# A change to a kernel

A Trainium2 kernel in raw Bass. Each change is traced through the code before it is run; then its result is given, and at the end why.

## The inputs

From the reference program:

~~~python
D_MODEL = 1024
BATCH = 1
SEQ = 256
DEPTH = 2
GRID_W = 64
CTX_LEN = 256
HEAD_DIM = 64
ROPE_THETA = 10000.0
Q_BLOCK = 128
EPS = 1e-6
B_WIDTH = D_MODEL // 4
B_GROUPS = 4
B_GROUP_DIM = B_WIDTH // B_GROUPS
POOL_WINDOWS = (2, 4, 8, 16)
A_WIDTH = D_MODEL - B_WIDTH
A_Q_HEADS = A_WIDTH // HEAD_DIM
A_KV_HEADS = A_Q_HEADS // 3
A_GROUP = A_Q_HEADS // A_KV_HEADS
A_KV_WIDTH = A_KV_HEADS * HEAD_DIM
A_IN_WIDTH = A_WIDTH + 2 * A_KV_WIDTH + B_WIDTH
D_CH = D_MODEL // 4
C_QK_DIM = HEAD_DIM
C_V_DIM = 2 * HEAD_DIM
C_WIDTH = D_MODEL - D_CH
C_HEADS = C_WIDTH // C_V_DIM
CONV_WIDTH = 31
C_IN_WIDTH = 3 * C_WIDTH + 2 * D_CH
FFN_HIDDEN = -(-8 * D_MODEL // (3 * 256)) * 256
ALPHA = (2.0 * DEPTH) ** 0.25
BETA = (8.0 * DEPTH) ** -0.25
F32 = jnp.float32
N_MEM = 256
N_MIXERS = 2
D_MIX = D_MODEL
ML_HEADS = 4
ML_HEAD_DIM = 192
ML_WIDTH = ML_HEADS * ML_HEAD_DIM
ML_CHUNK = 64
RG_WIDTH = 768
RG_BLOCKS = 8
RG_BLOCK_DIM = RG_WIDTH // RG_BLOCKS
RG_CONV = 4
RG_C = 8.0
def setup_inputs(seed=0):
    out = dict(first_inputs(seed))
    for name, value in second_inputs(seed + 1).items():
        if name != "x":
            out[name + "_2"] = value
    return out
def setup_inputs(seed=0):
    import zlib
    import numpy as np
    out = dict(_drawn_inputs(seed))
    spreads = {}
    factors = {'ab_q_gain': 8.0,
     'ab_k_gain': 8.0,
     'ab_pool_scale': 8.0,
     'cd_lambda_q1': 4.581,
     'cd_lambda_k1': 8.0,
     'cd_lambda_q2': 8.0,
     'cd_lambda_k2': 8.0,
     'cd_subln_gain': 8.0,
     'cd_conv_b': 8.0,
     'cd_conv_ln_g': 8.0,
     'cd_conv_ln_b': 8.0,
     'ada_b': 4.349,
     'mlstm_norm_g_2': 8.0,
     'rglru_conv_b_2': 7.358,
     'rglru_b_a_2': 22.698,
     'rglru_b_x_2': 8.0,
     'ln1_b_2': 3.363,
     'peer_w_q_2': 7.512,
     'peer_subkeys_2': 7.503,
     'peer_u_2': 8.0,
     'peer_v_2': 7.542,
     'ln2_b_2': 3.558}
    for name, (base, spread) in spreads.items():
        noise = np.random.default_rng([zlib.crc32(name.encode()), seed]).standard_normal(out[name].shape)
        drawn = base * np.exp(spread * noise) if base else spread * noise
        out[name] = __import__('jax').numpy.asarray(drawn.astype(out[name].dtype))
    for name, factor in factors.items():
        out[name] = (out[name] * factor).astype(out[name].dtype)
    return out
~~~

## The kernel

This version passes the check below. Parts that the changes do not touch are left out, as marked.

~~~python
import math
from contextlib import ExitStack
import numpy as np
import concourse.bass as bass
from concourse import mybir
ALU = mybir.AluOpType
ACT = mybir.ActivationFunctionType
F32 = mybir.dt.float32
F32R = mybir.dt.float32r
BF16 = mybir.dt.bfloat16
U32 = mybir.dt.uint32
AX_X = mybir.AxisListType.X
P = 128
D = 1024
T = 256
KD = D // P
DEPTH = 2
HD = 64
# ... lines 19 to 28 left out
RB = 96
NRB = 8
RG_C = 8.0
MH = 4
MDH = 192
# ... lines 34 to 37 left out
ROOT_MIN = 2.0 ** -115
R = 6
SPLIT = 3
QUARTER = D // 4
PHASES = 3
CTX, LAT = 0, 1
Q_ORDER = [0, 3, 1, 4, 2, 5, 6, 9, 7, 10, 8, 11]
def const_layout():
    at, off = {}, 0
# ... lines 47 to 49 left out
        at[name] = (off, off + n)
# ... lines 51 to 53 left out
    at, off = {}, 0
# ... lines 55 to 61 left out
        at[name] = (off, off + n)
# ... lines 63 to 86 left out
HALVES = [slice(0, HD), slice(HD, P)]
# ... lines 88 to 107 left out
READ, WRITE = 12, 16
# ... lines 109 to 111 left out
    blocks, at = [], ADA_FIRST[l]
    for n in range(n_products):
        blocks.append((f"project{l}", tensor, 1, n))
        for _ in range(ADA_AFTER[l][n]):
# ... lines 116 to 119 left out
    runs, at = [], ADA_BESIDE_FIRST[l]
    for n in ADA_BESIDE[l]:
        for _ in range(n):
# ... lines 123 to 139 left out
    return range(*done)
WEIGHTS = [("ada0", "ada0", 2 * KD, 0)] + project_weights(0, "ab_in", 12) + beside_weights(0) + [
# ... lines 142 to 148 stand in the diff
    return weight_blocks(tensor) + (QUERIES if tensor.startswith("peer") else 0)
def weight_blocks(tensor):
    return TILES[tensor.rstrip("01")]
def first_block(stage):
    total = 0
    for name, tensor, n, *_ in WEIGHTS:
        if name == stage:
            return total
        total += blocks_of(tensor, n)
    raise KeyError(stage)
# ... lines 159 to 170 left out
def split_before(stage):
    total = 0
    for name, tensor, n, *lo in WEIGHTS:
        if name == stage:
            return total
        if tensor in ("cd_in",):
            total += lo[0] in split_tiles(int(name[-1]))
# ... lines 178 to 184 stand in the diff
    def __init__(self, eng, sem):
        self.eng, self.sem, self.n = eng, sem, 0
# ... lines 187 to 192 left out
        self.at = 0
    def steps(self, eng, n, unit, step, phases=2):
        per = math.lcm(R // math.gcd(R, unit), phases)
        if self.at == 0 and n > per:
            self.steps(eng, per, unit, step, phases)
            self.steps(eng, n - per, unit, lambda i, par, b: step(i + per, par, b), phases)
            return
        turns = n // per
        if turns < 2:
            turns = 0
        base = self.at
        def blocks(k, it):
            out = []
            for b in range(unit):
                s = base + k * unit + b
                out.append((s % R, s // R + it * (per * unit // R), s + it * (per * unit), s % SPLIT))
            return out
        if turns:
            with eng.Fori(0, turns) as it:
                for k in range(per):
                    step(it * per + k, k % phases, blocks(k, it))
        for i in range(turns * per, n):
            step(i, i % phases, blocks(i, 0))
        self.at += n * unit
def program(nc, a, out, spread_rows):
    ctx = ExitStack()
    with ctx:
        def sb(name, shape, dt=F32):
            return ctx.enter_context(nc.sbuf_tensor(name, shape, dt))
        def sem(name):
            return ctx.enter_context(nc.semaphore(name))
        C_AT, C_N = const_layout()
# ... lines 225 to 235 left out
        cols = sb("cols", [P, 128])
        neg_lam = sb("neg_lam", [P, 1])
        eps_col = sb("eps_col", [P, 3])
# ... lines 239 to 241 left out
        h_split = sb("h_split", [P, PHASES, 2, T], F32R)
        ps = ctx.enter_context(nc.psum_tensor("ps", [P, 8, 512], F32))
        wide = ps[:, 0:4, :].rearrange("p b (c n) -> p (b c) n", c=2)
        wide_from = {0: wide, 4: ps[:, 4:8, :].rearrange("p b (c n) -> p (b c) n", c=2)}
        pair = ps[:, 4:6, :]
        single = ps[:, 6:8, :]
        def const(name, rows=P, lo_row=0):
            lo, hi = C_AT[name]
# ... lines 250 to 262 left out
        PROJ, MIXED, WORK = 0, 13312, 18432
        proj = part(PROJ, 26, 512)
        mixed = part(MIXED, 10, 512)
# ... lines 266 to 276 left out
        probs = part(WORK, 2, 2, 512)
        probsT = part(WORK + 2048, 2, 1024)
# ... lines 279 to 340 left out
        s_ready, m_ready, e_ready, d_ready, t_ready, pt_first, pt_second, o_ready, o_out = (sem(n) for n in (
# ... lines 342 to 346 left out
        tile_high, tile_low = sem("tile_high"), sem("tile_low")
# ... lines 348 to 354 left out
        m_cast, m_weight, m_mask, m_score, m_st, m_sum, m_head = (sem(n) for n in (
            "m_broadcast", "m_weights", "m_masked", "m_scores", "m_weighted", "m_summed", "m_divided"))
# ... lines 357 to 362 stand in the diff
                "query_kept", "keys_scored", "best_of_half", "candidates_ready", "places_ready", "picked_products",
                "picks_shifted", "picks_exp", "picks_ready", "picks_turned", "picks_kept"))
# ... lines 365 to 372 left out
        rooted = sem("rooted")
# ... lines 374 to 409 left out
        def enter(eng, name):
            for e in "pavg":
                n = stages_of(e, name)
                if n:
                    eng.wait_ge(stage[e], n)
        def units_of(l):
            units = []
            if l == 0:
                for s in (CTX, LAT):
                    nk = T if s == CTX else 2 * T
                    for j in range(6):
                        kv = Q_ORDER[2 * j] // 3 // 2
                        assert [Q_ORDER[2 * j + half] // 3 for half in range(2)] == [2 * kv, 2 * kv + 1]
                        for r in range(2):
                            at = s * T + r * P
                            units.append(dict(
                                nk=nk, diff=False, q=[proj[rows, j, at:at + P] for rows in HALVES],
# ... lines 427 to 429 left out
            elif l == 1:
                for h in range(6):
                    for r in range(2):
                        units.append(dict(
                            nk=2 * T, diff=True, q=[proj[rows, h, r * P:(r + 1) * P] for rows in HALVES],
# ... lines 435 to 437 left out
            else:
                for j in range(2):
                    for r in range(2):
                        units.append(dict(
                            nk=T, diff=False, q=[proj[rows, 24 + j, r * P:(r + 1) * P] for rows in HALVES],
# ... lines 443 to 445 left out
                            out=mixed[:, (6 if l == 2 else 8) + j, r * P:(r + 1) * P]))
# ... lines 447 to 459 stand in the diff
        def rg_tiles():
            return [proj[0:RB, 0:8, T:2 * T], proj[0:RB, 8:16, T:2 * T], proj[0:RB, 16:24, 0:T],
                    proj[0:RB, 16:24, T:2 * T], mixed[0:RB, 0:8, T:2 * T]]
# ... lines 463 to 466 left out
        def _(sp):
            lo, hi = C_AT["pick"]
# ... lines 469 to 496 left out
            def stream_peer(l):
# ... lines 498 to 501 left out
                def pair(j, b):
# ... lines 503 to 612 left out
        def _(pe):
            place = RingPlace()
            n_out = [0, 0]
            n_unit, n_ln, n_hid, n_mean, n_back, n_split, n_tile = [0], [0], [0], [0], [0], [0], [0]
            mm = nc.tensor.matmul
            def leave():
                pe.drain().then_inc(stage["p"], 1)
            def wait_filled(blk):
                slot, turn, _, _ = blk
                pe.wait_ge(filled[slot], (turn + 1) * 16)
            def hold_clock(bank, n):
                for _ in range(n):
                    mm(ps[:, bank, 0:T], const("ident"), consts[:, 0:T], start=True, stop=True)
# ... lines 626 to 639 left out
            def ada(l):
                pe.wait_ge(cond_loaded, 16 * 2)
                pe.wait_ge(silu_done, 1)
                def turn(n):
                    pe.wait_ge(ada_rows, 6 * l + n + 1)
                    if n >= 2:
                        pe.wait_ge(ada_out, 6 * l + n - 1)
                    for c in range(2):
                        at = (n % 2) * QUARTER + c * P
                        last = mm(pair[:, n % 2, 8 * c:8 * (c + 1)], ada_row[:, at:at + P], const("pick"),
                                  start=True, stop=True)
                    last.then_inc(ada_turned, 1)
# ... lines 652 to 698 left out
            def project_split(l):
# ... lines 700 to 719 left out
                tiles = len(project_tiles(l))
# ... lines 721 to 742 left out
            def project_early(l):
                tiles = project_tiles(l)
# ... lines 745 to 828 left out
            def attend(l):
                units = units_of(l)
                if l == 0:
                    hold_clock(7, 5)
# ... lines 833 to 840 stand in the diff
                    u = units[i]
# ... lines 842 to 848 stand in the diff
                    pe.wait_ge(d_ready, base + i + 1)
                    if base + i:
                        pe.wait_ge(pt_second, base + i)
                    if not u["diff"] and firsts + i:
# ... lines 853 to 859 stand in the diff
                    u = units[i]
                    pe.wait_ge(pt_second, base + i + 1)
                    if not u["diff"]:
                        pe.wait_ge(pt_first, firsts + i + 1)
                    if base + i:
                        pe.wait_ge(o_out, base + i)
                    chunks = u["nk"] // P
                    for c in range(chunks):
                        for half in range(1 if u["diff"] else 2):
                            rows = slice(0, P) if u["diff"] else HALVES[half]
                            last = mm(ps[rows, 6, (i % 2) * P:(i % 2 + 1) * P], u["v"](c, half),
                                      probsT[:, i % 2, half * 512 + c * P:half * 512 + (c + 1) * P],
                                      start=(c == 0), stop=(c == chunks - 1))
                    last.then_inc(o_ready, 1)
                def norm_sums(v):
                    for h in range(MH):
# ... lines 876 to 881 left out
                def later_memory(m, b):
                    wait_filled(b)
                    pe.wait_ge(e_ready, base + 4)
# ... lines 885 to 899 left out
                if l == 2:
# ... lines 901 to 911 left out
                    pe.wait_ge(e_ready, base + 3)
# ... lines 913 to 923 left out
                    pe.wait_ge(mn_v, 4)
                    residual()
# ... lines 926 to 931 stand in the diff
                        place.steps(pe, 1, 1, lambda _, par, b: (wait_filled(b[0]), ada_block(m // (6 * KD), m // KD % 6, m % KD, b[0])))
                scores(0)
# ... lines 934 to 941 stand in the diff
                    piece = piece_beside(l, i - 2)
# ... lines 943 to 945 left out
                        beside(i)
# ... lines 947 to 960 stand in the diff
            def residual():
                for r in range(2):
                    for k in range(KD):
                        mm(ps[:, 2 * r + k // 4, (k % 4) * P:(k % 4 + 1) * P], x[:, LAT, k, r * P:(r + 1) * P], const("alpha"),
                           start=(k % 4 == 0), stop=False, skip_group_check=True)
# ... lines 966 to 983 left out
            def out_project(name, tiles, between={}):
                base = split_before(name)
                def one(i, par, b):
# ... lines 987 to 992 left out
                    last = accumulate(i, rhs, b[0], rows, i == len(tiles) - 1, sums_at(name))
                    last.then_inc(block_used, 1)
                for i in range(len(tiles)):
                    place.steps(pe, 1, 1, lambda _, par, b: one(i, par, b))
# ... lines 997 to 1004 stand in the diff
                    if i == 0:
                        wait_filled(b)
                        for r in range(2):
                            for c in range(2):
                                last = mm(ps[:, 2 * r + c, :], tile[:, r * P:(r + 1) * P], ring[0:rows, b[0], c * 512:(c + 1) * 512],
                                          start=False, stop=False, skip_group_check=True)
                        last.then_inc(block_used, 1)
                    else:
# ... lines 1013 to 1020 stand in the diff
                n = token_norm_of(name)
                to = wide_from[sums_at(name)]
                if name in ("hidden01", "out11", "hidden11"):
                    hold_clock(7, 7)
# ... lines 1025 to 1317 left out
            for l in (2, 3):
# ... lines 1319 to 1330 left out
                    project(res, PROJECT_MEMORY)
                leave()
# ... lines 1333 to 1339 stand in the diff
            def parts(b):
                for blk in b:
# ... lines 1342 to 1361 left out
        def _(act):
            place = RingPlace()
            n_unit, n_hid, n_sq, n_follow, n_x = [0], [0], [0], [0], [0]
            f = nc.scalar.activation
            def leave():
                act.drain().then_inc(stage["a"], 1)
# ... lines 1368 to 1383 left out
            def project_split(l):
                tiles, splits, first = project_tiles(l), split_tiles(l), first_block(f"project{l}")
# ... lines 1386 to 1389 left out
                for n, (j, _, nt, _) in enumerate(tiles):
                    act.wait_ge(block_used, first + n + 1)
                    f(proj[:, j, 0:nt], pair[:, n % 2, 0:nt], ACT.Copy).then_inc(tile_out[n % 2], 1)
# ... lines 1393 to 1398 left out
            def project_rglru():
                r, i_, a_, th = rg_tiles()[1:5]
# ... lines 1401 to 1413 left out
                act.wait_ge(rg_v, 1)
                f(cols[0:RB, 16:24], cols[0:RB, 8:16], ACT.Exp, scale=-1.0).then_inc(rg_a, 1)
# ... lines 1416 to 1420 left out
                sigmoids(12, 16).then_inc(rg_a, 1)
                act.wait_ge(rg_a, 2)
                act.wait_ge(rg_v, 2)
                decays(0, 4).then_inc(rg_decayed, 1)
# ... lines 1425 to 1438 stand in the diff
                splits = split_tiles(l) if l in (1,) else []
                def high(n):
                    place.at = product_block(l, n)
                    slot, turn, _, _ = ring_block(product_block(l, n))
                    act.wait_ge(filled[slot], (turn + 1) * 16)
                    if splits.index(n) >= SPLIT:
                        act.wait_ge(block_used, product_block(l, splits[splits.index(n) - SPLIT]) + 1)
                    f(w_split[:, split_place(l, n), 0, :], ring[:, slot, :], ACT.Copy).then_inc(w_high, 1)
                if splits:
                    high(1)
                    for k in range(KD):
                        act.wait_ge(mod_ready if l else lat_ready, k + 1)
                        f(x_split[:, 0, k, :], hT[:, k, T:2 * T], ACT.Copy).then_inc(x_high, 1)
                    n_x[0] += 1
                    high(2)
                for n, (j, _, nt, _) in enumerate(project_tiles(l)):
                    act.wait_ge(block_used, product_block(l, n) + 1)
                    f(proj[:, j, 0:nt], pair[:, n % 2, 0:nt], ACT.Copy).then_inc(early_out, 1)
                    if n + SPLIT in splits:
                        high(n + SPLIT)
                    if l == 0 and n < len(ROPE[0]):
# ... lines 1460 to 1462 left out
                        f(work[:, (n % 2) * 512:(n % 2 + 1) * 512], proj[:, j, :], ACT.Square).then_inc(squared, 1)
# ... lines 1464 to 1469 left out
                    if l == 1 and n == GLU - 1:
                        act.wait_ge(early_out, len(project_tiles(0)) + GLU)
                        f(glu_gate, proj[:, 20:22, 0:T], ACT.Sigmoid).then_inc(conv_a, 1)
# ... lines 1473 to 1481 left out
                if l == 0:
                    n_sq[0] += len(ROPE[0])
                    act.wait_ge(lam_sum, 1)
                    f(cols[:, 38:40], cols[:, 36:38], ACT.Exp).then_inc(lam_exp, 1)
# ... lines 1486 to 1491 left out
            def keep_ada(l, n, done):
                act.wait_ge(block_used, done)
                f(ada_row[:, (n % 2) * QUARTER:(n % 2 + 1) * QUARTER], ada_sum(l, n), ACT.Copy).then_inc(ada_rows, 1)
            def root(dst, src, eps):
                f(dst, src, ACT.Sqrt, bias=eps_col[0:dst.shape[0], eps:eps + 1]).then_inc(rooted, 1)
# ... lines 1497 to 1504 left out
            def attend(l):
                units = units_of(l)
# ... lines 1507 to 1512 left out
                def exps(i):
                    act.wait_ge(m_ready, base + i + 1)
                    if base + i >= 2:
# ... lines 1516 to 1522 stand in the diff
                def turned(i):
                    u = units[i]
                    act.wait_ge(t_ready, base + i + 1)
# ... lines 1526 to 1532 stand in the diff
                    f(units[i]["out"], ps[:, 6, (i % 2) * P:(i % 2 + 1) * P], ACT.Copy).then_inc(o_out, 1)
                def keep_later(m):
                    act.wait_ge(block_used, first_block("attend2") + m + 1)
                    f(later_kv[:, m, :], ps[:, (1, 2, 3, 7)[m], 0:T], ACT.Copy).then_inc(later_kept, 1)
                n = len(units)
                if l == 2:
                    exps(0)
                    exps(1)
                    turned(0)
                    act.wait_ge(mn_v, 1)
                    f(norm_squares, mixed[:, 0:6, 0:T], ACT.Square).then_inc(mn_a, 1)
# ... lines 1544 to 1553 left out
                    heads(2)
                    turned(3)
                    keep_later(1)
# ... lines 1557 to 1562 stand in the diff
                exps(0)
                for i in range(n):
# ... lines 1565 to 1599 left out
            def token_norm(name, l, k12, split):
# ... lines 1601 to 1603 left out
                if split:
                    act.wait_ge(token_x, token_x_before(n + 1))
                    act.wait_ge(token_xa, token_x_before(n + 1))
                    for k in range(KD):
                        f(x_split[:, 0, k, :], x[:, LAT, k, :], ACT.Copy).then_inc(x_high, 1)
# ... lines 1609 to 1621 left out
            def input_highs(used):
                if used:
                    act.wait_ge(block_used, used)
                for k in range(KD):
                    act.wait_ge(h2_ready, KD * n_follow[0] + k + 1)
                    f(x_split[:, 0, k, :], h2[:, k, :], ACT.Copy).then_inc(x_high, 1)
                n_follow[0] += 1
                n_x[0] += 1
            def high_of(b, lag, rows=P):
                slot, turn, seq, w = b
# ... lines 1632 to 1637 stand in the diff
                    tile, rows = tiles[i]
                    place.steps(act, 1, 1, lambda _, par, b: high_of(b[0], SPLIT - 1, rows))
                    f(h_split[0:rows, i % PHASES, 0, :], tile, ACT.Copy).then_inc(tile_high, 1)
# ... lines 1641 to 1660 left out
            def keep_rows(name):
                for i in range(4):
                    if i < 3:
                        act.wait_ge(bank_ready, banks_ready_before(name) + i + 1)
                    else:
                        act.wait_ge(block_used, first_block(name) + blocks_in(name))
                    f(by_token[:, i // 2, (i % 2) * 512:(i % 2 + 1) * 512], ps[:, i, :], ACT.Copy).then_inc(rows_kept, 1)
# ... lines 1668 to 1803 left out
            for l in (2, 3):
                enter(act, f"project{l}")
                if l == 2:
                    first_highs("project2")
                    act.wait_ge(gates_v, 1)
                    f(work[0:MH, 768:1024], work[0:MH, 512:768], ACT.Exp, scale=-1.0).then_inc(gates_a, 1)
# ... lines 1810 to 1818 left out
                if l == 2:
                    enter(act, "mlstm")
                    for h in range(MH):
# ... lines 1822 to 1825 left out
                        for c in range(2):
                            at = (2 * (h % 2) + c) * T
                            f(work[:, at:at + T], pair[:, h % 2, 0:T], ACT.Exp, scale=-1.0,
                              bias=cols[:, c * MH + h:c * MH + h + 1]).then_inc(m_weight, 1)
                        f(work[:, 1024 + (h % 2) * T:1024 + (h % 2 + 1) * T], pair[:, h % 2, T:2 * T],
                          ACT.Exp).then_inc(m_weight, 1)
                    leave()
# ... lines 1833 to 1839 stand in the diff
        @block.vector
        def _(dve):
            chain = Chain(dve, chain_v)
            place = RingPlace()
            n_unit, n_follow, n_hid, n_sq, n_root, n_tile = [0], [0], [0], [0], [0], [0]
            v = nc.vector
            def leave():
                dve.drain().then_inc(stage["v"], 1)
            def inverse_root(t):
                n_root[0] += 1
                dve.wait_ge(rooted, n_root[0])
                chain(v.reciprocal(t, t))
            def head_norms():
# ... lines 1853 to 1855 left out
                dve.wait_ge(rooted, n_root[0])
                v.reciprocal(sub_columns, sub_columns).then_inc(sub_inverse, 1)
# ... lines 1858 to 1863 left out
            def rotate(l, i):
# ... lines 1865 to 1871 left out
                v.tensor_tensor(t, t, s, ALU.add).then_inc(roped, 1)
            def project_early(l):
# ... lines 1874 to 1876 left out
                def low(n):
                    slot = ring_block(product_block(l, n))[0]
                    dve.wait_ge(w_high, split_before(f"project{l}") + splits.index(n) + 1)
                    w = split_place(l, n)
                    v.tensor_tensor(w_split[:, w, 1, :], ring[:, slot, :], w_split[:, w, 0, :].bitcast(F32),
                                    ALU.subtract).then_inc(w_low, 1)
# ... lines 1883 to 1948 left out
            def attend(l):
                units = units_of(l)
                enter(dve, f"attend{l}")
                base = n_unit[0]
# ... lines 1953 to 1959 stand in the diff
                    b = 4 * (i % 2)
                    dve.wait_ge(e_ready, base + i + 1)
                    chain(v.reciprocal(cols[:, 24 + b:26 + b], cols[:, 16 + b:18 + b]))
                    one, two = (probs[:, i % 2, half, 0:units[i]["nk"]] for half in range(2))
                    if units[i]["diff"]:
                        v.tensor_scalar(cols[:, 26 + b:27 + b], cols[:, 25 + b:26 + b], neg_lam[:, 0:1], None, ALU.mult)
                        chain(v.tensor_scalar(one, one, cols[:, 24 + b:25 + b], None, ALU.mult))
                        last = v.scalar_tensor_tensor(one, two, cols[:, 26 + b:27 + b], one, ALU.mult, ALU.add)
                    else:
                        v.tensor_scalar(one, one, cols[:, 24 + b:25 + b], None, ALU.mult)
                        last = v.tensor_scalar(two, two, cols[:, 25 + b:26 + b], None, ALU.mult)
                    last.then_inc(d_ready, 1)
                def turned(i):
                    u = units[i]
# ... lines 1974 to 1980 stand in the diff
                        for rows, t in m_tiles(h, 0):
                            last = v.tensor_tensor(mixed[rows, t, 0:T], mixed[rows, t, 0:T], norm_means[rows, h, :],
                                                   ALU.subtract)
                    last.then_inc(mn_v, 1)
                def scaled(h):
                    dve.wait_ge(rooted, n_root[0] + 1 + h // 2)
# ... lines 1987 to 1993 left out
                if l == 2:
# ... lines 1995 to 2013 left out
                    for t in range(6):
                        v.scalar_tensor_tensor(mixed[:, t, 0:T], mixed[:, t, 0:T], param("mnorm", t),
                                               proj[:, 18 + t, 0:T], ALU.mult, ALU.mult)
                    n_unit[0] += n
# ... lines 2018 to 2023 stand in the diff
                    divided(i)
                    if i and not units[i - 1]["diff"]:
                        turned(i - 1)
# ... lines 2027 to 2034 stand in the diff
                    piece = piece_beside(l, i)
# ... lines 2036 to 2058 left out
            def gated_sum(name):
# ... lines 2060 to 2065 left out
                for k in range(KD):
                    complete(name, k)
                    v.scalar_tensor_tensor(res[:, k, :], wide_from[sums_at(name)][:, k, :], mod[:, l, part_ * KD + k, j:j + 1],
                                           x[:, s, k, :], ALU.mult, ALU.add).then_inc(res_ready, 1)
# ... lines 2070 to 2127 left out
            def out_lows(name, tiles, lo=1, hi=None):
                place.at = first_block(name) + lo
                base = split_before(name)
                for i in range(lo, hi or len(tiles)):
                    tile, rows = tiles[i]
                    place.steps(dve, 1, 1, lambda _, par, b: low_of(b[0], base + i, rows))
                    dve.wait_ge(tile_high, n_tile[0] + i)
                    v.tensor_tensor(h_split[0:rows, i % PHASES, 1, :], tile, h_split[0:rows, i % PHASES, 0, :].bitcast(F32),
                                    ALU.subtract).then_inc(tile_low, 1)
                if hi is None:
                    n_tile[0] += len(tiles) - 1
# ... lines 2139 to 2154 left out
            def hidden(name, n, unit, between):
                base, w_base = n_hid[0], split_before(name) - first_block(name)
                def low(b):
                    low_of(b, b[2] + (w_base + 1))
# ... lines 2159 to 2224 left out
            def mlstm():
# ... lines 2226 to 2234 left out
                def divided(h):
                    dve.wait_ge(m_sum, h + 1)
                    dve.wait_ge(m_weight, 3 * h + 3)
                    floor = work[:, 1024 + (h % 2) * T:1024 + (h % 2 + 1) * T]
                    den = wide[:, 4 * (h % 2) + 3, :]
                    chain(v.tensor_tensor(floor, den, floor, ALU.max))
                    chain(v.scalar_tensor_tensor(floor, den, -1.0, floor, ALU.mult, ALU.max))
                    chain(v.reciprocal(floor, floor))
                    (_, ta), (half, tb) = m_tiles(h, 0)
                    v.tensor_tensor(mixed[:, ta, 0:T], wide[:, 4 * (h % 2) + 2, :], floor, ALU.mult)
                    v.tensor_tensor(mixed[half, tb, 0:T], single[half, h % 2, 0:T], floor[half, :], ALU.mult)\
                        .then_inc(m_head, 1)
# ... lines 2247 to 2252 left out
            def rglru():
# ... lines 2254 to 2256 left out
                xc, r, i_, a_, th = rg_tiles()
# ... lines 2258 to 2261 left out
                for lo in (0, NRB // 2):
                    hi = lo + NRB // 2
                    for par in range(2):
                        dve.wait_ge(tile_out[par], n - (NRB - hi) // 2)
# ... lines 2266 to 2277 left out
                last.then_inc(rg_v, 1)
                dve.wait_ge(rg_v, 1)
                leave()
                dve.wait_ge(rg_a, 1)
# ... lines 2282 to 2284 left out
                v.tensor_scalar(cols[0:RB, 24:32], cols[0:RB, 48:56], -RG_C, None, ALU.mult)
                v.tensor_scalar(cols[0:RB, 32:40], cols[0:RB, 48:56], RG_C, None, ALU.mult).then_inc(rg_v, 1)
                dve.wait_ge(rg_a, 2)
# ... lines 2288 to 2311 stand in the diff
                base, first, w_base = PH * lb, first_block(name), split_before(name)
                low = low_of
                def top16(batch, low_between):
                    for wait, values, _, scores, _ in batch:
# ... lines 2316 to 2530 left out
            for l in (2, 3):
# ... lines 2532 to 2534 left out
                else:
# ... lines 2536 to 2542 stand in the diff
def constants():
    at, n = const_layout()
    c = np.zeros((P, n), np.float32)
    def put(name, value):
        lo, hi = at[name]
# ... lines 2548 to 2559 left out
        axis, half, i = (f % HD) // 32, (f % 32) // 16, f % 16
# ... lines 2561 to 2570 left out
    for g, w in enumerate(WINDOWS):
        lo, hi = np.clip(pos - w // 2, 0, T), np.clip(pos + (w - 1 - w // 2) + 1, 0, T)
# ... lines 2573 to 2580 left out
    rows = np.zeros((MH, MH, P))
    for h in range(MH):
        rows[h, h] = 1.0
    put("head_rows", rows)
    return c
def columns(v, width=P):
# ... lines 2587 to 2591 left out
def by_row(w, rows=P):
    return w.reshape(-1, rows, w.shape[1])
def turned(x):
    return x.T.reshape(-1, P, x.shape[0]).transpose(1, 0, 2)
def mlstm_order():
    a_ = [np.arange(h * MDH, h * MDH + P) for h in range(MH)]
    return np.concatenate(a_ + [np.arange(h * MDH + P, (h + 1) * MDH) for h in range(MH)])
def lay_out(i):
    a = {}
    a["consts"] = constants()
    at, n = param_layout()
    prm = np.zeros((P, n), np.float32)
    def put(name, value):
        lo, hi = at[name]
# ... lines 2606 to 2618 left out
        lo = (g % 2) * 64
# ... lines 2620 to 2652 left out
    heads = np.concatenate([np.arange(h * HD, (h + 1) * HD) for h in Q_ORDER])
# ... lines 2654 to 2686 left out
~~~

## The check

Each version is built for the chip and then run in the instruction-level simulator with its race detector on. The run must end, and the outputs must be finite and agree with the reference within bounds. A version can fail by a data race, a semaphore race, a deadlock, NaN or inf, wrong values, a read of memory that it has not written, or a refusal by the build. The simulator fills memory that was never written with NaN and refuses most reads of bytes that still belong to an earlier tile.

## Change 1, to the kernel above

~~~diff
--- before.py
+++ after.py
@@ -142,7 +142,7 @@
            ("out00", "ab_out", 8), ("out01", "ab_out", 8), ("hidden00", "ffn0", 0), ("hidden01", "ffn0", 0)] + project_weights(1, "cd_in", 22) + beside_weights(1) + [("out11", "cd_out", 8), ("hidden11", "ffn1", 0),
            ("project2", "ml_in", 26), ("project2", "kv0", 4), ("attend2", "kv1", 4), ("out21", "ml_out", 8), ("hidden2", "peer0", 0),
            ("project3", "rg_in_r", 16), ("project3", "rg_in_q", 2),
-           ("out31", "rg_out_q", 2), ("out31", "rg_out_r", NRB), ("hidden3", "peer1", 0)]
+           ("out31", "rg_out_r", NRB), ("out31", "rg_out_q", 2), ("hidden3", "peer1", 0)]
 def blocks_of(tensor, n):
     if n:
         return n
@@ -178,7 +178,7 @@
         if tensor == "ml_in":
             total += len(split_tiles(2))
         if name.startswith("out"):
-            total += n - (tensor != "rg_out_r")
+            total += n - (tensor != "rg_out_q")
         total += 0 if n else weight_blocks(tensor) - (len(PLAIN) if tensor.startswith("peer") else 0)
     raise KeyError(stage)
 class Chain:
@@ -357,6 +357,7 @@
         mn_v, mn_p, mn_a = sem("mnorm_v"), sem("mnorm_p"), sem("mnorm_a")
         rg_v, rg_a, rg_p = sem("rglru_v"), sem("rglru_a"), sem("rglru_p")
         rg_half = sem("rglru_half_of_r")
+        rg_mixed = sem("rglru_halves_mixed")
         rg_decayed = sem("rglru_decays")
         q_kept, k_score, k_best, k_cand, k_place, k_product, k_shift, k_exp, k_pick, k_turn, k_keep = (
             sem(n) for n in (
@@ -447,13 +448,17 @@
             return units
         def first_heads(l):
             return 24 if l == 1 else sum(len(units_of(m)) for m in range(l) if m != 1)
-        def scores_at(i, nk):
+        def scores_at(l, i, nk):
+            if l == 3:
+                return ps[:, 5 + 2 * (i % 2), :].rearrange("p (r n) -> p r n", r=2)
             return ps[:, 2 * (i % 2):2 * (i % 2) + 2, 0:nk]
+        def turned_at(l, half, lo, hi):
+            return ps[:, 4, half * T + lo:half * T + hi] if l == 3 else pair[:, half, lo:hi]
         def out_tiles(l, n):
             lo = n * T if l == 0 else 0
             if l < 3:
                 return [(mixed[:, k, lo:lo + T], P) for k in range(KD)]
-            return [(mixed[:, k, 0:T], P) for k in (8, 9)] + [(mixed[0:RB, k, 0:T], RB) for k in range(NRB)]
+            return [(mixed[0:RB, k, 0:T], RB) for k in range(NRB)] + [(mixed[:, k, 0:T], P) for k in (8, 9)]
         def m_tiles(h, first):
             half = slice((h % 2) * HD, (h % 2 + 1) * HD)
             return [(slice(0, P), first + h), (half, first + 4 + h // 2)]
@@ -833,8 +838,6 @@
                 if l == 2:
                     pe.wait_ge(m_head, 3)
                     hold_clock(4, 8)
-                if l == 3:
-                    hold_clock(3, 10)
                 enter(pe, f"attend{l}")
                 base, firsts = n_unit[0], first_heads(l)
                 def scores(i):
@@ -842,7 +845,7 @@
                     if base + i >= 2:
                         pe.wait_ge(e_ready, base + i - 1)
                     for r in range(2):
-                        last = mm(scores_at(i, u["nk"])[:, r, :], u["q"][r], u["k"][r], start=True, stop=True)
+                        last = mm(scores_at(l, i, u["nk"])[:, r, :], u["q"][r], u["k"][r], start=True, stop=True)
                     last.then_inc(s_ready, 1)
                 def turn(i):
                     u = units[i]
@@ -853,7 +856,7 @@
                         pe.wait_ge(pt_first, firsts + i)
                     for half in range(1 if u["diff"] else 2):
                         for c in range(u["nk"] // P):
-                            last = nc.tensor.transpose(pair[:, half, c * P:(c + 1) * P],
+                            last = nc.tensor.transpose(turned_at(l, half, c * P, (c + 1) * P),
                                                        probs[:, i % 2, half, c * P:(c + 1) * P], const("ident"))
                     last.then_inc(t_ready, 1)
                 def heads(i):
@@ -926,6 +929,28 @@
                     n_unit[0] += n
                     leave()
                     return
+                if l == 3:
+                    scores(0)
+                    scores(1)
+                    residual()
+                    turn(0)
+                    scores(2)
+                    pe.wait_ge(rg_mixed, 1)
+                    out_blocks("out31", out_tiles(3, LAT), 0, 1)
+                    turn(1)
+                    heads(0)
+                    scores(3)
+                    out_blocks("out31", out_tiles(3, LAT), 1, 2)
+                    turn(2)
+                    heads(1)
+                    out_blocks("out31", out_tiles(3, LAT), 2, 3)
+                    turn(3)
+                    heads(2)
+                    out_blocks("out31", out_tiles(3, LAT), 3, 4)
+                    heads(3)
+                    n_unit[0] += n
+                    leave()
+                    return
                 def beside(i):
                     at = ADA_BESIDE_FIRST[l] + sum(ADA_BESIDE[l][:i])
                     for m in range(at, at + ADA_BESIDE[l][i]):
@@ -934,8 +959,8 @@
                 scores(1)
                 if l < 2:
                     beside(0)
-                if l != 1:
-                    hold_clock(5, 3 if l == 0 else 5)
+                if l == 0:
+                    hold_clock(5, 3)
                 for i in range(n):
                     if i + 2 < n:
                         scores(i + 2)
@@ -947,14 +972,11 @@
                     if i:
                         heads(i - 1)
                     turn(i)
-                if l == 3:
-                    residual()
                 for i in (n - 2, n - 1):
                     piece = piece_beside(l, i)
                     if piece is not None:
                         ada_turn(piece // 6, piece % 6)
-                if l < 2:
-                    hold_clock(0, 4 if l == 0 else 3)
+                hold_clock(0, 4 if l == 0 else 3)
                 heads(n - 1)
                 n_unit[0] += n
                 leave()
@@ -997,8 +1019,7 @@
                     if i in between:
                         between[i]()
                 n_tile[0] += len(tiles) - 1
-            def out_tokens(name, tiles):
-                enter(pe, name)
+            def out_blocks(name, tiles, lo, hi):
                 base = split_before(name)
                 def one(i, b):
                     tile, rows = tiles[i]
@@ -1013,8 +1034,11 @@
                         pe.wait_ge(w_low, base + i)
                         pe.wait_ge(tile_low, n_tile[0] + i)
                         token_rows(i % PHASES, b, False, i == len(tiles) - 1, rows)
-                for i in range(len(tiles)):
+                for i in range(lo, hi):
                     place.steps(pe, 1, 1, lambda _, par, b: one(i, b[0]))
+            def out_tokens(name, tiles, lo=0):
+                enter(pe, name)
+                out_blocks(name, tiles, lo, len(tiles))
                 n_tile[0] += len(tiles) - 1
                 turn_tokens(name, token_rows_at["out"])
             def turn_tokens(name, scaled):
@@ -1333,7 +1357,7 @@
                 if l == 2:
                     mlstm()
                 attend(l)
-                out_tokens(f"out{l}{LAT}", out_tiles(l, LAT))
+                out_tokens(f"out{l}{LAT}", out_tiles(l, LAT), 4 if l == 3 else 0)
                 peer(l)
         def hidden_steps(eng, place, name, n, unit, part_of, make, between):
             place.at = first_block(name) + SPLIT
@@ -1425,14 +1449,14 @@
                 project("project3", PROJECT[3][3:4], PROJ, 12)
                 decays(4, 8).then_inc(rg_decayed, 1)
                 project("project3", PROJECT[3][4:5], PROJ, 14)
+                for half in range(2):
+                    act.wait_ge(rg_v, 3 + half)
+                    f(r[:, 4 * half:4 * half + 4, :], r[:, 4 * half:4 * half + 4, :], ACT.Sqrt).then_inc(rooted, 1)
                 n = sum(run[1] for run in PROJECT[2] + PROJECT_MEMORY + PROJECT[3][0:5]) // 2
                 for par in range(2):
                     act.wait_ge(tile_out[par], n)
                 f(proj[0:RB, 0:NRB, 0:T], proj[0:RB, 0:NRB, 0:T], ACT.Gelu).then_inc(rg_a, 1)
                 project("project3", PROJECT[3][5:6], PROJ, 16)
-                for half in range(2):
-                    act.wait_ge(rg_v, 3 + half)
-                    f(r[:, 4 * half:4 * half + 4, :], r[:, 4 * half:4 * half + 4, :], ACT.Sqrt).then_inc(rooted, 1)
             def project_early(l):
                 if l:
                     enter(act, f"project{l}")
@@ -1516,7 +1540,7 @@
                         act.wait_ge(t_ready, base + i - 1)
                     b = 4 * (i % 2)
                     for r in range(2):
-                        last = f(probs[:, i % 2, r, 0:units[i]["nk"]], scores_at(i, units[i]["nk"])[:, r, :], ACT.Exp,
+                        last = f(probs[:, i % 2, r, 0:units[i]["nk"]], scores_at(l, i, units[i]["nk"])[:, r, :], ACT.Exp,
                                  bias=cols[:, 8 + b + r:9 + b + r], scale=HD ** -0.5,
                                  accum_out=cols[:, 16 + b + r:17 + b + r])
                     last.then_inc(e_ready, 1)
@@ -1526,7 +1550,7 @@
                     if base + i >= 2:
                         act.wait_ge(o_ready, base + i - 1)
                     half = 0 if u["diff"] else 1
-                    f(probsT[:, i % 2, half * 512:half * 512 + u["nk"]], pair[:, half, 0:u["nk"]], ACT.Copy)\
+                    f(probsT[:, i % 2, half * 512:half * 512 + u["nk"]], turned_at(l, half, 0, u["nk"]), ACT.Copy)\
                         .then_inc(pt_second, 1)
                 def heads(i):
                     act.wait_ge(o_ready, base + i + 1)
@@ -1557,6 +1581,31 @@
                     heads(3)
                     keep_later(2)
                     keep_later(3)
+                    n_unit[0] += n
+                    leave()
+                    return
+                if l == 3:
+                    f(cols[:, 32:33], eps_col[:, 0:1], ACT.Exp)
+                    out_weight_high(1)
+                    out_weight_high(2)
+                    exps(0)
+                    exps(1)
+                    turned(0)
+                    out_tile_high(1)
+                    exps(2)
+                    out_weight_high(3)
+                    out_tile_high(2)
+                    turned(1)
+                    heads(0)
+                    exps(3)
+                    out_tile_high(3)
+                    turned(2)
+                    heads(1)
+                    turned(3)
+                    out_weight_high(4)
+                    out_tile_high(4)
+                    heads(2)
+                    heads(3)
                     n_unit[0] += n
                     leave()
                     return
@@ -1632,6 +1681,12 @@
                 act.wait_ge(filled[slot], (turn + 1) * 16)
                 act.wait_ge(block_used, seq - lag)
                 f(w_split[0:rows, w, 0, :], ring[0:rows, slot, :], ACT.Copy).then_inc(w_high, 1)
+            def out_weight_high(i):
+                place.at = first_block("out31") + i
+                place.steps(act, 1, 1, lambda _, par, b: high_of(b[0], SPLIT - 1, RB))
+            def out_tile_high(i):
+                act.wait_ge(rg_mixed, i // 4 + 1)
+                f(h_split[0:RB, i % PHASES, 0, :], mixed[0:RB, i, 0:T], ACT.Copy).then_inc(tile_high, 1)
             def out_highs(name, tiles, lo=1, hi=None):
                 place.at = first_block(name) + lo
                 for i in range(lo, hi or len(tiles)):
@@ -1833,7 +1888,7 @@
                 attend(l)
                 enter(act, f"out{l}{LAT}")
                 load_root()
-                out_highs(f"out{l}{LAT}", out_tiles(l, LAT))
+                out_highs(f"out{l}{LAT}", out_tiles(l, LAT), 5 if l == 3 else 1)
                 ahead(l, 1)
                 token_norm(f"out{l}{LAT}", l, 1, True)
                 peer(l)
@@ -1953,7 +2008,7 @@
                 def maxima(i):
                     b = 4 * (i % 2)
                     dve.wait_ge(s_ready, base + i + 1)
-                    chain(v.tensor_reduce(cols[:, b:b + 2], scores_at(i, units[i]["nk"]), AX_X, ALU.max))
+                    chain(v.tensor_reduce(cols[:, b:b + 2], scores_at(l, i, units[i]["nk"]), AX_X, ALU.max))
                     v.tensor_scalar(cols[:, 8 + b:10 + b], cols[:, b:b + 2], -HD ** -0.5, None,
                                     ALU.mult).then_inc(m_ready, 1)
                 def divided(i):
@@ -1974,7 +2029,7 @@
                     dve.wait_ge(t_ready, base + i + 1)
                     if base + i >= 2:
                         dve.wait_ge(o_ready, base + i - 1)
-                    v.tensor_copy(probsT[:, i % 2, 0:u["nk"]], pair[:, 0, 0:u["nk"]]).then_inc(pt_first, 1)
+                    v.tensor_copy(probsT[:, i % 2, 0:u["nk"]], turned_at(l, 0, 0, u["nk"])).then_inc(pt_first, 1)
                 def centre():
                     dve.wait_ge(mn_p, 1)
                     for h in range(MH):
@@ -2018,6 +2073,29 @@
                     leave()
                     return
                 maxima(0)
+                if l == 3:
+                    def low(i):
+                        out_lows("out31", out_tiles(3, LAT), i, i + 1)
+                    maxima(1)
+                    divided(0)
+                    rglru_product(0)
+                    turned(0)
+                    divided(1)
+                    maxima(2)
+                    rglru_product(1)
+                    low(1)
+                    turned(1)
+                    divided(2)
+                    low(2)
+                    maxima(3)
+                    divided(3)
+                    low(3)
+                    turned(2)
+                    turned(3)
+                    low(4)
+                    n_unit[0] += n
+                    leave()
+                    return
                 for i in range(n):
                     if i + 1 < n:
                         maxima(i + 1)
@@ -2027,8 +2105,6 @@
                     piece = piece_beside(l, i - 2)
                     if piece is not None:
                         biased(piece // 6, piece % 6)
-                    if l == 3:
-                        rglru_scans(i)
                 if not units[n - 1]["diff"]:
                     turned(n - 1)
                 for i in (n - 2, n - 1):
@@ -2288,24 +2364,23 @@
                 chain(v.tensor_tensor(i_, i_, xc, ALU.mult))
                 for half in range(2):
                     dve.wait_ge(rg_decayed, half + 1)
-                    rh, th_h = r[:, 4 * half:4 * half + 4, :], th[:, 4 * half:4 * half + 4, :]
-                    chain(v.tensor_scalar(rh, th_h, 1.0, None, ALU.add))
-                    chain(v.reciprocal(rh, rh))
-                    chain(v.scalar_tensor_tensor(rh, th_h, 2.0, rh, ALU.mult, ALU.mult))
-                    v.tensor_scalar(rh, rh, ROOT_MIN, None, ALU.max).then_inc(rg_v, 1)
-            def rglru_scans(i):
-                xc, r, i_, a_, th = rg_tiles()
-                if i % 2 == 0:
+                    at = slice(4 * half, 4 * half + 4)
+                    chain(v.tensor_tensor(r[:, at, :], a_[:, at, :], a_[:, at, :], ALU.mult))
+                    chain(v.scalar_tensor_tensor(r[:, at, :], r[:, at, :], 1.0, th[:, at, :], ALU.add, ALU.mult))
+                    v.tensor_scalar(r[:, at, :], r[:, at, :], ROOT_MIN, None, ALU.max).then_inc(rg_v, 1)
+                for half in range(2):
+                    at = slice(4 * half, 4 * half + 4)
                     n_root[0] += 1
                     dve.wait_ge(rooted, n_root[0])
-                    half = slice(2 * i, 2 * i + 4)
-                    chain(v.tensor_tensor(i_[:, half, :], i_[:, half, :], r[:, half, :], ALU.mult))
-                for g in (2 * i, 2 * i + 1):
-                    last = v.tensor_tensor_scan(xc[:, g, :], a_[:, g, :], i_[:, g, :], 0.0, ALU.mult, ALU.add)
-                if i == 3:
+                    chain(v.tensor_tensor(i_[:, at, :], i_[:, at, :], r[:, at, :], ALU.mult))
+                    for g in range(4 * half, 4 * half + 4):
+                        last = v.tensor_tensor_scan(xc[:, g, :], a_[:, g, :], i_[:, g, :], 0.0, ALU.mult, ALU.add)
                     chain(last)
-                    dve.wait_ge(rg_a, 3)
-                    v.tensor_tensor(mixed[0:RB, 0:NRB, 0:T], xc, proj[0:RB, 0:NRB, 0:T], ALU.mult)
+            def rglru_product(half):
+                at = slice(4 * half, 4 * half + 4)
+                dve.wait_ge(rg_a, 3)
+                v.tensor_tensor(mixed[0:RB, at, 0:T], rg_tiles()[0][:, at, :], proj[0:RB, at, 0:T], ALU.mult)\
+                    .then_inc(rg_mixed, 1)
             def peer(l):
                 name = f"hidden{l}"
                 lb = l - 2
@@ -2536,7 +2611,7 @@
                     rglru()
                 attend(l)
                 enter(dve, f"out{l}{LAT}")
-                out_lows(f"out{l}{LAT}", out_tiles(l, LAT))
+                out_lows(f"out{l}{LAT}", out_tiles(l, LAT), 5 if l == 3 else 1)
                 token_norm(f"out{l}{LAT}", l, 1, True)
                 early_low(l, 1)
                 peer(l)
~~~

### Trace

1. The hunks, in order.
- WEIGHTS: in out31 the 8 `rg_out_r` blocks now precede the 2 `rg_out_q` blocks.
- `split_before`: the subtracted one moves to the other tensor's entry.
- New semaphore `rg_mixed`.
- `scores_at(l,...)`: l=3 uses bank 5 or 7 as [P,2,256]. `turned_at`: l=3 uses bank 4. `out_tiles(3)`: RB tiles 0..7, then 8, 9.
- PE attend: `hold_clock(3,10)` removed; new l=3 branch with `residual()` and out blocks 0..3; `hold_clock` conditions narrowed.
- `out_tokens` split into `out_blocks`; l=3 resumes at 4.
- ACT `project_rglru`: the Sqrt pair moves ahead of the Gelu.
- ACT attend l=3: dummy Exp into `cols[:, 32:33]`, weight and tile highs 1..4; `out_highs` resumes at 5.
- DVE attend l=3: `rglru_product`, lows 1..4; `out_lows` resumes at 5.
- DVE `rglru`: new formula for r, scans moved inside; product split in halves.

2. Counts. `split_before` gave 2−1+8=9 and now gives 8−1+2=9, which equals `len(tiles) - 1`. `rooted` still gets two increments and `n_root` two steps, with no other root printed between the old and new places. PE consumes blocks 0..3 in attend and 4..9 later through `place.steps`, ten in all. ACT gives highs 1..4 then 5..9, DVE lows likewise. `out_lows(..., i, i+1)` has `hi` set, so `n_tile` is unchanged until the call with `hi=None` adds 9. The SP stream of ring blocks is left out. The counts agree.

3. Formula. Old: r = 2·th/(1+th). With th = tanh(u) and a = e^(−u), this is 1−e^(−2u) = 1−a². New: (a²+1)·th = (1+a²)(1−a²)/(1+a²) = 1−a². The ±RG_C columns 24:32 and 32:40 fit that reading; `decays` itself is left out. `a_` is a new read at this point, behind `dve.wait_ge(rg_decayed, half + 1)`, the wait that already guarded `th`. Each op is chained. ACT's Sqrt waits `rg_v` 3+half, raised by the `max`. DVE then waits `rooted`. The algebra holds under the stated reading.

4. Can the early Sqrt deadlock? ACT raises `rg_decayed` twice, runs `PROJECT[3][4:5]`, then waits `rg_v` ≥ 3, 4. DVE needs only `rg_a` ≥ 2 and `rg_decayed`, both earlier in ACT's stream. PE may stall on `tile_out`, but DVE's waits on `tile_out` come before `rg_v` 1. No cycle forms.

5. PSUM at l=3. Banks 0..3 hold `residual()` and the out sums, 4 the transposes, 5 and 7 the scores, 6 the heads. nk = T = 256, so both halves fit one bank.
- Scores: `scores(2)` rewrites bank 5 after `e_ready` ≥ base+1; DVE's max precedes that through `m_ready`. Both matmuls use start=True and neither accumulates.
- The two score matmuls take `q` on partitions 0:64 and 64:128. They formerly wrote two banks and now write one. The Trainium skill, "PSUM — Partial Sum Buffer", states that two TensorE writes from different row tiles of one tiling mode into one bank × quadrant collide. Start partitions 0 and 64 with K=64 are different row tiles, both write all 128 output partitions, and no wait lies between the two `mm` calls. This is a bank conflict.
- Transposes: PE `turn(i)` waits `pt_second` ≥ base+i and `pt_first` ≥ firsts+i, so PE against readers is ordered.
- Readers: ACT `turned(0)` waits `t_ready` ≥ base+1 and reads `ps[:, 4, 256:512]`. DVE `turned(0)` waits the same value and reads `ps[:, 4, 0:256]`. Formerly these were banks 5 and 4. Does anything order the two reads? ACT's preceding waits, besides the stage waits of `enter`, are `m_ready`, `t_ready` of earlier units, `filled`, `block_used`; DVE's are `s_ready`, `e_ready`, `rg_a` and its own `chain_v`. `m_ready` base+2 comes from `maxima(1)`, before DVE's `turned(0)`. `e_ready` base+1 comes from `exps(0)`, before ACT's `turned(0)`. Neither read waits for the other, and `o_ready` waits are common to both. The same page counts ScalarE-read with VectorE-read on one bank × quadrant as a collision, disjoint columns included. This is a second unordered bank pair, on all four units.

6. The dummy `f(cols[:, 32:33], eps_col[:, 0:1], ACT.Exp)`. It writes 128 partitions of column 32. DVE wrote `cols[0:RB, 32:40]` with `then_inc(rg_v, 1)`, which ACT waited on at `rg_v` 2; that write is ordered. The readers of column 32 would be ACT's `decays` as a pointer scale (left out). Those raise `rg_decayed`, which DVE waits on before raising `rg_v` 3 and 4, which ACT now waits on. The stage ends with `leave()`, a drain, in lines left out. Attend uses columns 0..30 only: b=4 gives 28:30 and 30:31. The dummy carries no increment of its own, but the attend's `leave()` drains it. The chain through `rg_v` closes the suspicion.

7. `rglru_product` inputs. `xc` comes from the scans, each half ended by `chain(last)`. `proj[0:RB, at, 0:T]` comes from Gelu, guarded by `rg_a` ≥ 3. It writes `mixed[0:RB, at, 0:T]`; `th` lives in columns T:2T, and attention output goes to tiles 8, 9. PE block 0 waits `rg_mixed` ≥ 1. ACT `out_tile_high(i)` waits i//4+1: 1 for i=1..3, 2 for i=4. DVE's low reads after `tile_high`. These are covered.

8. Reuse of split buffers. `out_weight_high(1)` waits `block_used` ≥ seq−2, the block before out31's first; (2) waits block first−1 done... corrected: seq = first+2, so `block_used` ≥ first, all earlier blocks. (3) waits first+1, block 0 used. (4) waits first+2, block 1 used; slot 4%3=1 was block 1's. `out_tile_high(4)` writes `h_split` phase 1 after that same wait, so block 1's reads are complete. Phases 1, 2, 0 for tiles 1..3 are first uses in this stage. Closed by `act.wait_ge(block_used, seq - lag)`.

9. Deadlock trace in attend 3. PE block 0 needs `rglru_product(0)`, after `divided(0)`, available. ACT `out_weight_high(3)` needs block 0: met. PE `turn(1)` needs `divided(1)` and both `turned(0)`: earlier in their streams. Block 1 needs `low(1)`: after `maxima(2)`, which needs `scores(2)`, issued earlier. `turn(2)` needs `divided(2)`, after `exps(2)`. Block 2 needs `low(2)`; `heads(1)` needs both `turned(1)`, and DVE reaches it after `low(1)`. `turn(3)` needs DVE `turned(2)`, after `low(3)`, which needs `out_tile_high(3)`, after `exps(3)`, `maxima(3)`, `scores(3)`: all reachable without `turn(3)`. Block 3 then runs and `low(4)` follows block 1. Every wait can be met.

10. Weighing. Counts, algebra and waits close. Two bank conflicts remain on printed lines. First met is the pair of row-tiled score matmuls into bank 5 in `scores(0)`, present on every schedule. Next is the unordered ACT and DVE read of bank 4 in `turned(0)`. Both fall under a PSUM bank conflict. The uncertain part is whether the race detector models these two cases; the Trainium skill does not say. The forecast is a data race.

Verdict before the run: it fails with a data race (chance of passing: 35 in 100).

### Result

The version failed with a data race.

~~~text
PsumBankConflict: PSUM bank conflict (core 0): PE WRITE(ps) and the earlier PE WRITE(ps) both use PSUM bank 5, partitions 0-31, and nothing orders them: the earlier instruction is PE instruction #12686 and engine PE is only synchronized with PE instructions through #12685. PSUM collision: two Tensor Engine matmuls from different row tiles (stationary operands at SBUF partitions 0 and 64, tiling mode 64x128) write the same PSUM bank quadrant (partitions 0-127 and 0-127) without ordering. The PE array runs different row tiles of one tiling mode concurrently; on trn2 this is NRT error 1004 (PSUM_COLLISION) at 4 or more fp32 columns per matmul and silently wrong sums at 1-2 columns.
Prior Instruction I-11667 :  PE Matmult wait:S[exp_ready]>=39 out=[dt.float32@ps_set+2560:[[4096, 128], [1, 256]]] in=[dt.float32@consts_set+1152:[[2952, 64], [1, 256]], dt.float32@arena_set+12288:[[24064, 64], [1, 128]]] start_tensor_calc=True stop_tensor_calc=True tile_size=(64, 128) tile_position=(0, 0) 
Current Instruction I-11668 :  PE Matmult out=[dt.float32@ps_set+2816:[[4096, 128], [1, 256]]] in=[dt.float32@consts_set+190080:[[2952, 64], [1, 256]], dt.float32@arena_set+1552384:[[24064, 64], [1, 128]]] start_tensor_calc=True stop_tensor_calc=True tile_size=(64, 128) tile_position=(64, 0)  update:S[scores_ready]++1
~~~

## Trying a fix

Step 5 found both faults. I-11667 and I-11668 are the `r` = 0 and `r` = 1 matmuls of a unit in bank 5 (offsets 2560 and 2816, tiles at 0 and 64). The repair orders those two, and also the `turned` readers of bank 4.

~~~diff
--- before.py
+++ after.py
@@ -359,4 +359,5 @@
         rg_half = sem("rglru_half_of_r")
         rg_mixed = sem("rglru_halves_mixed")
+        score_row_done = sem("score_row_done")
         rg_decayed = sem("rglru_decays")
         q_kept, k_score, k_best, k_cand, k_place, k_product, k_shift, k_exp, k_pick, k_turn, k_keep = (
@@ -846,4 +847,7 @@
                         pe.wait_ge(e_ready, base + i - 1)
                     for r in range(2):
+                        if l == 3 and r:
+                            last.then_inc(score_row_done, 1)
+                            pe.wait_ge(score_row_done, i + 1)
                         last = mm(scores_at(l, i, u["nk"])[:, r, :], u["q"][r], u["k"][r], start=True, stop=True)
                     last.then_inc(s_ready, 1)
@@ -1551,4 +1555,6 @@
                         act.wait_ge(o_ready, base + i - 1)
                     half = 0 if u["diff"] else 1
+                    if l == 3:
+                        act.wait_ge(pt_first, first_heads(l) + i + 1)
                     f(probsT[:, i % 2, half * 512:half * 512 + u["nk"]], turned_at(l, half, 0, u["nk"]), ACT.Copy)\
                         .then_inc(pt_second, 1)
~~~

Each second score matmul now waits for the first one's completion, and ACT reads bank 4 only after DVE's `pt_first`. DVE reaches every `turned(i)` using highs and exps that ACT issues before its own `turned(i)`, so no cycle forms. The next `pt_first` increment follows `pt_second`, hence the new wait. One semaphore is added. Left-out lines may still hide a race that this conflict masked, but a pass is likelier than not. Chance of passing: 77 in 100.

The patched version passed the check.

The run confirms that the check reports nothing more with both waits in; it was not run on a chip. No run kept the score wait and left out the bank 4 wait, so whether the check needs that hunk is untested; it rests on the rule in step 5. The patch cures the reported conflict and keeps the change's layout and schedule. At l=3 it gives up the overlap of a unit's two score matmuls and that of the ACT and DVE copies out of bank 4.

## Why change 1 failed

The deciding rule comes from the message and from the Trainium skill, "PSUM — Partial Sum Buffer": matmuls from different row tiles of one tiling mode may not write one bank quadrant without synchronization between them. The same `mm` loop stood in the original kernel, protected by `2 * (i % 2):2 * (i % 2) + 2`, one bank per `r`. A chip would be harmed: at 256 columns per matmul the skill page gives error 1004 (not run).

The trace in hindsight. Step 5 decided it. One clause of step 8 is off by one and changes nothing: for `out_weight_high(1)`, `block_used` ≥ first−1 covers blocks only through first−2, not the block just before out31's first. Two smaller slips change nothing either. In step 3 the `max` is not chained; it raises `rg_v`, on which ACT waits. In step 1 only the bank 5 `hold_clock` condition is narrowed; the `if l < 2` before the bank 0 one is dropped, and the other layers return before it. The result settles step 10's doubt for the row-tile case: the detector models it. For the ACT and DVE reads of bank 4 the doubt stays open: the failing run stopped before them, and the patched version already orders them. Steps 3 and 6 rested on the left-out `decays`, step 2 on the left-out SP stream, step 4 on left-out `tile_out` code.

To carry over. When a change packs two matmul outputs into one PSUM bank, check the start partitions of their operands: matmuls from different row tiles of one tiling mode that write the same quadrant of a bank need a wait or an explicit drain between them, or else separate banks. Check also whether two engines then use the same quadrant of that bank with no wait between them.
